# A change to a kernel

A Trainium2 kernel in raw Bass. Each change is traced through the code before it is run; then its result is given, and at the end why.

## The inputs

From the reference program:

~~~python
D_MODEL = 1024
BATCH = 1
SEQ = 256
DEPTH = 2
N_MIXERS = 4
HEAD_DIM = 64
N_HEADS = D_MODEL // HEAD_DIM
ROT_DIM = HEAD_DIM // 4
ROPE_THETA = 500000.0
Q_BLOCK = 128
DIL_CONFIGS = ((128, 1), (512, 4), (2048, 16))
N_HEADS_DIL = 8
DIL_GROUP_WIDTH = N_HEADS_DIL * HEAD_DIM
DIL_IN_WIDTH = len(DIL_CONFIGS) * 3 * DIL_GROUP_WIDTH
IDX_HEADS = 8
IDX_DIM = 64
TOPK_TOKENS = 256
DSA_IN_WIDTH = 3 * D_MODEL + IDX_HEADS * IDX_DIM + IDX_DIM + IDX_HEADS
MOBA_BLOCK = 256
MOBA_TOPK = 3
MOBA_Q_CHUNK = 32
D_FF = 4 * D_MODEL
PLE_DIM = 256
EPS = 1e-6
GRID_W = 64
CTX_LEN = 256
ROPE_THETA_2 = 10000.0
N_MOD = 6
MLA_HEADS = 8
MLA_NOPE = 64
MLA_ROPE = 32
MLA_V = 64
MLA_Q_RANK = 384
MLA_KV_RANK = 256
POOL_WINDOWS = (2, 4, 8, 16)
POOL_WIDTH = 512
POOL_GROUP = POOL_WIDTH // len(POOL_WINDOWS)
MIX0_IN = MLA_Q_RANK + MLA_KV_RANK + MLA_ROPE + POOL_WIDTH
MIX0_OUT = MLA_HEADS * MLA_V + POOL_WIDTH
GQA_HEADS = 8
GQA_KV_HEADS = 2
GQA_HEAD_DIM = 128
D_FF_2 = 2816
CONV_W = 3
def setup_inputs(seed=0):
    out = dict(first_inputs(seed))
    for name, value in second_inputs(seed + 1).items():
        if name != "x":
            out[name + "_2"] = value
    return out
def setup_inputs(seed=0):
    import zlib
    import numpy as np
    out = dict(_drawn_inputs(seed))
    spreads = {}
    factors = {'g_ple': 7.303,
     'ctx_2': 2.94,
     'b_mod_2': 2.848,
     'mla_g_q_2': 8.0,
     'mla_g_kv_2': 8.0,
     'pool_scale_2': 6.97,
     'gqa_g_q_2': 8.0,
     'gqa_g_k_2': 8.0,
     'ffn_conv_b_2': 8.0}
    for name, (base, spread) in spreads.items():
        noise = np.random.default_rng([zlib.crc32(name.encode()), seed]).standard_normal(out[name].shape)
        drawn = base * np.exp(spread * noise) if base else spread * noise
        out[name] = __import__('jax').numpy.asarray(drawn.astype(out[name].dtype))
    for name, factor in factors.items():
        out[name] = (out[name] * factor).astype(out[name].dtype)
    return out
~~~

## The kernel

This version passes the check below. Parts that the changes do not touch are left out, as marked.

~~~python
from contextlib import ExitStack
import concourse.bass as bass
import numpy as np
from concourse import mybir
F32 = mybir.dt.float32
F32R = mybir.dt.float32r
I32 = mybir.dt.int32
ALU = mybir.AluOpType
ACT = mybir.ActivationFunctionType
AX = mybir.AxisListType
P = 128
D = 1024
S = 256
# ... lines 14 to 29 left out
SPLIT = 3
# ... lines 31 to 74 left out
        self.noted, self.seen, self.count, self.engine, self.sems = noted, {}, {}, {}, {}
        self.last = {}
    def raised(self, engine, family, key=None, by=1):
# ... lines 78 to 86 left out
    def after(self, family, key=None):
# ... lines 88 to 91 left out
FAMILIES = """weights_high weights_low weights_used scalar_step vector_step
 group_read_s group_read_v operand_high operand_low stat_squares stat_summed rstd_ready
 normed moved rotated swapped scores weights_exp weights_normed turned turned_copied attended
 ple_done max_ready fail_ready fail_summed stick_weights masked mod_taken mod_added mod_rows mod_turned mod_kept gated_silu tiles_ready squares_folded half_moved first_tile modulated""".split()
def build(nc, A, out, noted, dry_stop=None):
    C = Counting(noted)
    with ExitStack() as ctx:
        for f in FAMILIES:
            C.sems[f] = ctx.enter_context(nc.semaphore(f))
        landed = [ctx.enter_context(nc.semaphore(f"landed{i}")) for i in range(RAW)]
        mod_landed = [ctx.enter_context(nc.semaphore(f"mod_landed{i}")) for i in range(5)]
        loaded = {n: ctx.enter_context(nc.semaphore(f"loaded_{n}")) for n in ("squares", "rows", "more_rows", "freq", "pos", "x", "ctx", "arena", "p")}
        stored = ctx.enter_context(nc.semaphore("stored"))
        def sb(name, shape, dt=F32):
            return ctx.enter_context(nc.sbuf_tensor(name, shape, dt))
# ... lines 107 to 110 left out
        whi = sb("whi", [P, SPLIT, SLOT], F32R)
        wlo = sb("wlo", [P, SPLIT, SLOT], F32R)
# ... lines 113 to 135 left out
        ps = ctx.enter_context(nc.psum_tensor("ps", [P, 8, 512], F32))
# ... lines 137 to 200 left out
        phases = []
        def linear(name, W, nk, cols, T, kind, mode="T", m=P, xin=("u", 0), kmax=8, tok0=0, k0=0, split=True, last=None):
# ... lines 203 to 223 left out
        for l in range(2):
# ... lines 225 to 236 left out
            else:
# ... lines 238 to 244 left out
                phase("softmax", what="dil")
                linear("dil_out", A["w_out_dil"][0], 4, pairs(0, D), S, "y")
            phases[-1].update(stat="y")
# ... lines 248 to 250 left out
            phases[-1].update(stat="y")
# ... lines 252 to 254 left out
        for l in range(2):
# ... lines 256 to 260 left out
            if l == 0:
# ... lines 262 to 269 left out
                phase("softmax", what="mla")
                linear("mix_out", A["mix0_w_out_2"][0], 8, pairs(0, D), T2, "gated", last=(0, 2))
                phases[-1].update(mod=(0, 2), stat="h")
            else:
# ... lines 274 to 276 left out
                linear("gqa_v", Wi, 8, pairs(D + 256, 256), T2, "v", mode="V")
                phase("softmax", what="gqa")
                linear("gqa_out", A["gqa_w_out_2"][0], 8, pairs(0, D), S, "gated")
                phases[-1].update(mod=(1, 2), stat="h")
# ... lines 281 to 290 left out
            phases[-1]["stat"] = "h"
        phase("final")
        if dry_stop is not None:
# ... lines 294 to 305 left out
        mla_i = max((i for i, p in enumerate(phases) if p.get("what") == "mla"), default=None)
        def jobs_at(name):
            return min((c["r"] for c in chunks if c["job"]["name"] == name), default=len(chunks))
        def unbroken(p, q):
# ... lines 310 to 314 left out
            return all(o["kind"] == "linear" and "stat" not in o and o["evac"] != "gate" for o in between)
# ... lines 316 to 322 left out
        free_at, early = 1, 0
        for ck in chunks:
            r, job = ck["r"], ck["job"]
            room = share.get(job["name"], 0)
            if (job.get("stat") or job["name"] == "stick_qk") and ck["g"] + 1 == len(job["groups"]):
# ... lines 328 to 332 left out
            while room > 0 and todo and r >= free_at and (todo[0][0]["i"] < 5) == (r < jobs_at("mix_p")):
                st, c, k = todo[0]
                n = len(mod_tiles)
                early += st["i"] < 5
                slot = n % 3 if st["i"] < 5 else 3 + (n - early) % 2
# ... lines 338 to 346 left out
                if not todo or todo[0][0] is not st:
# ... lines 348 to 352 left out
        assert not todo or dry_stop is not None
        splits = chunks
        for p in phases:
# ... lines 356 to 386 left out
            elif p["name"] in ("stick_out", "dil_out", "gqa_out"):
# ... lines 388 to 398 left out
            elif before["kind"] == "linear" and p["x"][0] == "u" and not before.get("stat"):
                p["barrier"] = False
        gi = 0
        for p in phases:
            if p["kind"] == "linear":
                for g in p["groups"]:
                    for c in g:
                        c["gi"] = gi
                    gi += 1
        def paired(p, g):
            if p["T"] != S or p["evac"] not in ("y", "relu2", "gated") or p["name"] == "dil_out":
                return False
            return not p.get("stat") or g + 1 < len(p["groups"])
        def first_order(p):
            return (4, 5, 6, 7, 0, 1, 2, 3) if p["name"] == "mix_out" else range(p["groups"][0][0]["kn"])
        taken_ahead = dict(stick_out=4, dil_out=2, mix_out=4, gqa_out=5)
        def tail(p, g):
            return bool(p.get("stat")) and g + 1 == len(p["groups"])
        def tail_square(p, j):
            return sq[:, 1, j * S:(j + 1) * S] if p["T"] == S else sq[:, j, :]
        VREADS = {"gate", "relu2", "y", "gated", "gated2", "conv", "poolw"}
        group_sem = {}
        for p in phases:
            if p["kind"] == "linear":
                for g in p["groups"]:
# ... lines 424 to 429 stand in the diff
            if p["kind"] != "linear" or phases[p["i"] + 1]["kind"] in ("linear", "final", "dump", "cnorm"):
                return [], []
            s = p["groups"][-1][-1]["s"]
            return [], [s + 2, s + SPLIT] if p["name"] in ("dil_out", "pool_w") else [s + SPLIT]
        def waiting_splits(i):
            if phases[i]["kind"] == "linear" or i + 1 >= len(phases) or phases[i + 1]["kind"] != "linear":
                return []
            while i >= 0 and phases[i]["kind"] != "linear":
                i -= 1
            return late_splits(phases[i])[1] if i >= 0 else []
        def second_chunk(i):
            if phases[i]["kind"] != "join":
                return None
            q = phases[i + 1] if phases[i + 1]["evac"] != "ple" else phases[i + 2]
            return q["groups"][1][0]["s"]
        def shared_tile(p, k):
# ... lines 446 to 461 left out
        pool_group = next((p["groups"][0][0]["gi"] for p in phases if p.get("evac") == "poolw"), None)
        latent_bank = next((p["groups"][0][0]["gi"] % 2 * 2 for p in phases if p.get("name") == "uv"), 0)
        entry_i = next((p["i"] for p in phases if p["kind"] == "entry"), None)
# ... lines 465 to 469 left out
        def context_step(p, g, j):
            if entry_i is None or p["i"] not in (entry_i - 1, entry_i - 4):
                return None
            return (p["i"] == entry_i - 1, g, j)
        def embedding_banks(p):
            b = (p["groups"][0][0]["gi"] % 2) * 2
# ... lines 476 to 495 left out
                return u2[:, :, off + k, tokens(p)]
            if name == "o":
                return o2[:, :, off + k, :]
            return hid2[:, :, (off + k) * S:(off + k + 1) * S]
        def half_sum(p, c):
            g = c["g"]
            if p["evac"] == "y":
                return y[:, 2 * g:2 * g + 2, 0:S]
            return work[:, c["gi"] % 2, :, 0:S]
        def halves_of(g):
            b = (g["gi"] % 2) * 2
            return ps[:, b:b + 2, 0:S], ps[:, b:b + 2, S:T2]
        def acc(g, T, cols=None):
            if g["job"]["evac"] == "qk1":
                return ps[:, g["gi"] % 2, :].rearrange("p (j c) -> p j c", j=2)
            b = (g["gi"] % 2) * 2
# ... lines 512 to 519 stand in the diff
                for pair in range(4):
                    for q in range(2):
                        for hd in (2 * pair, 2 * pair + 1):
                            nk = q + 1
                            o = (hd % 2) * 64
                            prod = []
                            for g in range(3):
                                prod.append((qk2[o:o + 64, g * 8 + hd // 2, q * P:(q + 1) * P],
                                             qk2[o:o + 64, g * 8 + 4 + hd // 2, 0:nk * P], g * nk * P))
                            vals = [v2[:, kt, g * 512 + hd * 64:g * 512 + hd * 64 + 64] for g in range(3) for kt in range(nk)]
                            units.append(dict(prod=prod, W=3 * nk * P, mask=(0 if q == 0 else 384), vals=vals,
                                              scale=HD ** -0.5, rows=(o, o + 64), pair=pair, q=q, opair=pair, col=q * P))
            if what == "mla":
                for pair in range(4):
                    for q in range(2):
                        for seg in (1, 0):
# ... lines 536 to 545 left out
            if what == "gqa":
# ... lines 547 to 579 left out
        def at(family, key=None):
            return C.sems[family], C.after(family, key)
# ... lines 582 to 584 left out
        block = ctx.enter_context(nc.Block())
# ... lines 586 to 631 left out
        def _(pe):
# ... lines 633 to 644 left out
            def context_sums(g):
                pe.wait_ge(*at("stat_squares", ("ctx", g)))
                for j in range(2):
                    last = mm(ps[:, 4, 0:S], ones, work[:, g % 2, j, :], g == 0 and j == 0, g == 3 and j == 1)
                last.then_inc(*up("stat_summed", ("ctx", g)))
            def entry_pe(p):
                cs = [grp[0] for grp in p["groups"]]
                def segment(c, sl, key, sums=False):
                    for k in range(KD):
                        if sums and k == 4:
                            square_sums(entry_i, 2)
                            square_sums(entry_i, 3)
                        pe.wait_ge(*at("operand_low", key(k)))
                        for j in range(2):
                            w = [b[:, c["s"] % SPLIT, k * c["C"] + j * P:k * c["C"] + (j + 1) * P] for b in (whi, wlo)]
                            o = ps[:, (c["gi"] % 2) * 2 + j, sl]
# ... lines 661 to 664 left out
                for n, c in enumerate(cs):
                    pe.wait_ge(*at(group_sem[c["gi"] - 2], ("group", c["gi"] - 2)))
                    pe.wait_ge(*at("weights_low", c["s"]))
                    segment(c, slice(S, T2), lambda k: ("ctx", k), sums=n == 1)
                for c in cs:
                    segment(c, slice(0, S), lambda k: (entry_i, k)).then_inc(*up("weights_used", c["s"]))
# ... lines 671 to 675 left out
            def root_turned(i):
                pe.wait_ge(*at("rstd_ready", i))
# ... lines 678 to 681 left out
            def swap_pending():
                while pending:
                    q, g = pending.pop()
                    tile, perm, _, _, r = rotation(q, g)
                    pe.wait_ge(*at("group_read_s", ("group", q["groups"][g][0]["gi"])))
                    if swaps[0] >= 2:
                        pe.wait_ge(*at("rotated", swaps[0] - 2))
                    if q["evac"] == "qg" and g == 0:
                        pe.wait_ge(*at("rstd_ready", ("head", swaps[0] - 1)))
# ... lines 691 to 703 left out
            def stick_scores(j):
                if j == 0:
                    for q in (0, 1):
                        pe.wait_ge(*at("turned_copied", ("ctx", q)))
# ... lines 708 to 710 left out
                if j % 2 == 0:
                    pe.wait_ge(*at("group_read_s", ("group", phases[stick_i - 2]["groups"][j + 1][0]["gi"])))
# ... lines 713 to 720 left out
            def last_values(t, k0, k1):
                c = phases[stick_i - 1]["groups"][0][0]
                if k0 == 0:
                    pe.wait_ge(*at(group_sem[c["gi"] - 2 + t], ("group", c["gi"] - 2 + t)))
                    pe.wait_ge(*at("weights_low", c["s"]))
                o = ps[:, (c["gi"] % 2) * 2 + t, 0:256]
                for k in range(k0, k1):
                    w = [b[:, c["s"] % SPLIT, k * 256:(k + 1) * 256] for b in (whi, wlo)]
# ... lines 729 to 734 left out
            def stick_fails(j, only=None):
                for hd in (2 * j, 2 * j + 1) if only is None else (2 * j + only,):
# ... lines 737 to 741 left out
            def stick_attend(j):
                if j == 0:
                    for q in (2, 3):
                        pe.wait_ge(*at("turned_copied", ("ctx", q)))
# ... lines 746 to 762 left out
            def out_ahead(p, ks):
                c, T = p["groups"][0][0], p["T"]
                order = first_order(p)
                for k in ks:
# ... lines 767 to 769 left out
                    for j in range(2):
                        w = [b[:, c["s"] % SPLIT, k * c["C"] + j * P:k * c["C"] + (j + 1) * P] for b in (whi, wlo)]
                        bank = ps[:, (c["gi"] % 2) * 2 + j, :]
# ... lines 773 to 785 left out
            def linear_pe(p):
                T = p["T"]
                idle(p.get("idle", 0))
                for g, grp in enumerate(p["groups"]):
                    for c in grp:
                        if p["evac"] == "gate" and c["first"] and g < 2:
                            pe.wait_ge(*at("moved", ("ple", p["i"] - 1, (c["gi"] % 2) * 2 + 1)))
                        elif c["first"] and c["gi"] >= 2:
                            pe.wait_ge(*at(group_sem[c["gi"] - 2], ("group", c["gi"] - 2)))
                        pe.wait_ge(*at("weights_low", c["s"]))
                        s = c["s"] % SPLIT
                        A_ = acc(c, T)
                        if p["mode"] == "T":
# ... lines 799 to 808 left out
                            for n, ((j, c0, m), k) in enumerate(steps):
# ... lines 810 to 814 left out
                                if paired(p, g):
                                    bank = ps[:, (c["gi"] % 2) * 2 + j, :]
# ... lines 817 to 825 left out
                                if tail(p, g) and j == 0 and en:
# ... lines 827 to 831 left out
                        else:
                            nt, C_ = T // P, c["C"]
                            for t in range(nt):
                                b, col = (t, 0) if nt == 2 else (t // 2, (t % 2) * 256)
                                o = ps[:, (c["gi"] % 2) * 2 + b, col:col + C_]
# ... lines 837 to 853 left out
                        step = context_step(p, g, grp.index(c))
                        if step in ((False, 2, 2), (False, 3, 0)):
                            context_sums(2 * (g - 2))
                            context_sums(2 * (g - 2) + 1)
                        if step == (True, 3, 0):
                            square_sums(entry_i, 0)
                            square_sums(entry_i, 1)
# ... lines 861 to 871 left out
                            last = pe.transpose(ps[:, 5, j * P:j * P + n], rows[0:n, j, :], ident[0:n, 0:n])
                        last.then_inc(*up("turned", "more_rows"))
                    if p["name"].startswith("ff_out") and g == 1:
                        pe.wait_ge(loaded["arena"], p["arena_value"])
                        for k in range(2):
                            for t in range(2):
                                last = pe.transpose(ps[:, 5, k * S + t * P:k * S + (t + 1) * P], pin[t][:, k * P:(k + 1) * P], ident)
                        last.then_inc(*up("turned", (p["i"], "p")))
                    if p["name"] == "dil_qk0" and g == 1:
                        root_turned(p["sums"])
                    if p["name"] == "dil_qk0" and g == 2:
                        pe.wait_ge(*at("turned_copied", (p["sums"], "root")))
                    swap_pending()
                    if rotation(p, g):
                        pending.append((p, g))
                if p["i"] + 1 == final_i:
# ... lines 888 to 893 stand in the diff
                        last = mm(ps[:, 4, 0:T], ones, tail_square(p, j), False, j == 1)
                    last.then_inc(*up("stat_summed", (p["i"], 3)))
                    if p["name"].startswith("ff_out"):
                        ple_pe(phases[p["i"] + 2], 1)
                        ple_pe(phases[p["i"] + 2], 0)
            def output_turned(k):
                pe.wait_ge(*at("normed" if k >= 6 else "moved", (final_i, k)))
                for t in range(2):
                    last = pe.transpose(ps[:, output_bank(t, k // 4), (k % 4) * P:(k % 4 + 1) * P], y[:, k, t * P:(t + 1) * P], ident)
                last.then_inc(*up("turned", (final_i, k)))
            def output_sums(p):
                pe.wait_ge(*at("squares_folded", (p["i"], 2)))
                for t in range(2):
                    mm(ps[:, 4, t:t + 1], rstd[:, t * P:(t + 1) * P], ones[:, 0:1], t == 0, False)
                for j in range(2):
                    pe.wait_ge(*at("stat_squares", (p["i"], "tile", j)))
# ... lines 910 to 914 left out
            def ple_pe(p, half):
# ... lines 916 to 920 left out
                pe.wait_ge(*at(group_sem[c["gi"] - before], ("group", c["gi"] - before)))
                s = c["s"] % SPLIT
# ... lines 923 to 933 left out
            def pool_pe(p):
# ... lines 935 to 937 left out
                pe.wait_ge(*at("rstd_ready", (latent_i, "kv")))
                s = c["s"] % SPLIT
# ... lines 940 to 947 left out
            def mod_products(r):
                st = mod_place.get(r)
                if st is None:
                    return
                pe.wait_ge(*at("mod_taken", ("set", st["i"])))
                for q in range(4):
                    a, unit = (q % 2, q // 2) if len(st["vecs"]) == 2 else (q // 2, q % 2)
                    last = mm(ps[32 * q:32 * q + 32, 7, :], unit_row[:, :], mod_sum(st, a)[:, 2 * unit:2 * unit + 2, :], True, True)
                last.then_inc(*up("mod_added", st["i"]))
            def mod_turn(r):
                st = mod_place.get(r)
                if st is None:
                    return
                pe.wait_ge(*at("mod_rows", st["i"]))
                for j in range(4):
                    last = pe.transpose(ps[:, 6, j * P:(j + 1) * P], modrow[:, j * P:(j + 1) * P], ident)
                last.then_inc(*up("mod_turned", st["i"]))
            def context_turned(q):
                if q == 0:
                    pe.wait_ge(loaded["ctx"], 16)
                for k in (2 * q, 2 * q + 1):
# ... lines 969 to 987 stand in the diff
                    for sem, value in ended(i):
                        pe.wait_ge(sem, value)
                if kind == "init":
                    pe.wait_ge(loaded["squares"], 16)
                    pe.wait_ge(loaded["x"], 16)
                    for g in range(4):
                        if g >= 3:
                            pe.wait_ge(*at("turned_copied", ("x", g - 3)))
                        for k in (2 * g, 2 * g + 1):
                            for t in range(2):
                                last = pe.transpose(ps[:, 1 + g % 3, (k % 2) * S + t * P:(k % 2) * S + (t + 1) * P], xin[:, t, k * P:(k + 1) * P], ident)
                        last.then_inc(*up("turned", ("x", g)))
                elif kind == "stats" and i == 1:
                    for g in range(4):
                        pe.wait_ge(*at("stat_squares", (i, g)))
                        for j in range(2):
# ... lines 1004 to 1021 left out
                elif kind == "stick":
# ... lines 1023 to 1030 left out
                    stick_fails(6, 1)
                    last_values(1, 2, 4)
                    stick_fails(7, 0)
                    last_values(1, 4, 8)
                    stick_fails(7, 1)
                    pe.wait_ge(*at("group_read_s", ("group", phases[i - 1]["groups"][0][0]["gi"])))
                    stick_attend(6)
                    pe.wait_ge(*at("stick_weights", (stick_i, 12)))
                    pe.wait_ge(*at("stick_weights", (stick_i, 13)))
                    out_ahead(phases[i + 1], (0,))
                    stick_attend(7)
                    out_ahead(phases[i + 1], (1, 2, 3))
                elif kind == "softmax":
                    units = softmax_units(p["what"])
                    wide = p["what"] == "dil"
                    bank_w = 384 if wide else 512
# ... lines 1047 to 1052 stand in the diff
                                pe.wait_ge(*at("max_ready", (i, n - 2)))
                            if not wide and n >= 4:
                                pe.wait_ge(*at("weights_exp", (i, n - 4)))
                        for j, (_, rhs, col) in enumerate(us[0]["prod"]):
                            width = rhs.shape[-1]
                            c0 = 0
                            while c0 < width:
                                w = min(width - c0, bank_w - (col + c0) % bank_w)
                                ends = j + 1 == len(us[0]["prod"]) and c0 + w == width
                                for u in us:
                                    n = u["n"]
                                    lhsT, rhs_, _ = u["prod"][j]
                                    bank = (n % 2) * 2 + (col + c0) // bank_w if wide else score_bank(p["what"], n)
                                    last = mm(ps[:, bank, (col + c0) % bank_w:(col + c0) % bank_w + w], lhsT, rhs_[:, c0:c0 + w], True, True)
                                    if ends:
                                        last.then_inc(*up("scores", (i, n)))
# ... lines 1069 to 1079 left out
                    def turn(u):
# ... lines 1081 to 1084 left out
                        if p["what"] == "mla" and n < 2:
# ... lines 1086 to 1092 left out
                    def attend(m):
# ... lines 1094 to 1096 left out
                        if p["what"] == "mla" and m in (0, 2):
                            pe.wait_ge(*at("group_read_v", ("pool", 2 + m // 2)))
                        if wide and m == 0:
                            pe.wait_ge(*at("group_read_s", ("group", phases[i - 1]["groups"][0][0]["gi"])))
# ... lines 1101 to 1109 left out
                    def last_values(k0, k1):
# ... lines 1111 to 1113 left out
                        for k in range(k0, k1):
                            w = [b[:, c["s"] % SPLIT, k * 256:(k + 1) * 256] for b in (whi, wlo)]
# ... lines 1116 to 1125 left out
                    ahead = dict(mla=2, dil=1, gqa=4)[p["what"]]
                    for m in range(ahead):
                        if p["what"] == "mla" and m == 1:
                            pool_pe(phases[i - 1])
                            second = phases[i - 2]["groups"][1][0]["gi"]
                            pe.wait_ge(*at(group_sem[second], ("group", second)))
# ... lines 1132 to 1135 left out
                    before_turn = dict(dil={7: (0,)}, mla={15: (5,)}, gqa={})[p["what"]]
                    behind_turn = dict(dil={7: (1,)}, mla={15: (6,)}, gqa={14: (0,), 15: (2,)})[p["what"]]
                    behind_attend = dict(dil={}, mla={13: (4,), 14: (7,)}, gqa={13: (1,), 14: (3, 4)})[p["what"]]
                    def banks_left():
                        for n in range(N - 4, N):
                            if wide and n % 2 * 2 == q["groups"][0][0]["gi"] % 2 * 2 and n >= N - 2:
                                pe.wait_ge(*at("max_ready", (i, n)))
                            if not wide and score_bank(p["what"], n) // 2 == q["groups"][0][0]["gi"] % 2:
# ... lines 1144 to 1148 left out
                    for m in range(M):
                        if p["what"] != "gqa" and m + ahead < M:
# ... lines 1151 to 1157 left out
                        if p["what"] == "gqa" and m + ahead < M:
# ... lines 1159 to 1165 left out
        def _(act):
# ... lines 1167 to 1170 left out
            def split_high(s):
# ... lines 1172 to 1176 left out
                if s >= SPLIT:
                    act.wait_ge(*at("weights_used", s - SPLIT))
                act.wait_ge(*own())
                nc.scalar.activation(whi[:, s % SPLIT, 0:n], raw[:, c["r"] % RAW, 0:n], ACT.Copy).then_inc(
# ... lines 1181 to 1209 left out
            def head_rstd_pending():
                while pending:
# ... lines 1212 to 1218 left out
                    nc.scalar.activation(dst, dst, ACT.Exp, scale=-0.5).then_inc(*up("rstd_ready", ("head", n)))
# ... lines 1220 to 1226 left out
            def squares_of(p, g):
                T, i = p["T"], p["i"]
                src = y if p["stat"] == "y" else h
                act.wait_ge(*at("group_read_v", ("group", p["groups"][g][0]["gi"])))
# ... lines 1231 to 1242 left out
            def last_tile(p, j):
# ... lines 1244 to 1246 left out
                if p["stat"] == "y":
# ... lines 1248 to 1252 left out
                    nc.scalar.activation(y[:, 6 + j, 0:S], tile, ACT.Copy, scale=gain(phases[i + 1], 6 + j)).then_inc(
                        *up("group_read_s", ("group", c["gi"])))
# ... lines 1255 to 1262 left out
            def rstd_of(i, T):
# ... lines 1264 to 1268 left out
                nc.scalar.activation(rstd[:, 0:T], lnv[:, 0:T], ACT.Exp, scale=-0.5).then_inc(
                    *up("rstd_ready", i))
# ... lines 1271 to 1273 left out
            def output_roots(i):
# ... lines 1275 to 1279 left out
                nc.scalar.activation(roots, roots, ACT.Exp, scale=-0.5).then_inc(*up("rstd_ready", i))
# ... lines 1281 to 1286 left out
            def context_squares(g):
                if g >= 2:
                    act.wait_ge(*at("stat_summed", ("ctx", g - 2)))
                act.wait_ge(*own())
                nc.scalar.activation(work[:, g % 2, :, :], h[:, 2 * g:2 * g + 2, S:T2], ACT.Square).then_inc(*up("stat_squares", ("ctx", g)))
            def context_root():
                act.wait_ge(*at("stat_summed", ("ctx", 3)))
# ... lines 1294 to 1296 left out
                nc.scalar.activation(rstd[:, S:T2], rstd[:, S:T2], ACT.Exp, scale=-0.5).then_inc(*up("rstd_ready", "ctx"))
            def modulated_high(k, s_):
                sl, key = slice(s_ * S, (s_ + 1) * S), ("ctx", k) if s_ else (entry_i, k)
# ... lines 1300 to 1304 left out
            def context_part(step):
                if step in ((False, 2, 0), (False, 2, 2)):
                    context_squares(step[2])
                    context_squares(step[2] + 1)
                elif step == (False, 3, 0):
# ... lines 1310 to 1312 left out
                elif step in ((True, 1, 0), (True, 2, 0)):
                    g = step[1] - 1
                    act.wait_ge(*at("tiles_ready", (entry_i - 1, g)))
                    residual_squares(entry_i, g)
# ... lines 1317 to 1321 left out
            def latent_root(name, n, bank, r):
# ... lines 1323 to 1326 left out
                nc.scalar.activation(r, lnv[:, :], ACT.Exp, scale=-0.5).then_inc(*up("rstd_ready", (latent_i, name)))
# ... lines 1328 to 1352 left out
            def gate_exp(p, g):
                e = ge[:, g % 2, :, :]
                act.wait_ge(*at("group_read_v", ("group", p["groups"][g][0]["gi"])))
# ... lines 1356 to 1367 left out
            def evac(p, grp):
                c = grp[0]
                T, kind, i, g = p["T"], p["evac"], p["i"], c["g"]
                key = ("group", c["gi"])
                A_ = acc(c, T)
                if kind in ("ple", "poolw") or tail(p, g):
# ... lines 1374 to 1390 left out
                elif kind == "v":
                    nt = T // P
                    C_ = c["C"]
                    src = ps[:, (c["gi"] % 2) * 2:(c["gi"] % 2) * 2 + 2, 0:C_ if nt == 2 else 512]
# ... lines 1395 to 1479 left out
            def context_copied(q):
                act.wait_ge(*at("turned", ("ctx", q)))
                act.wait_ge(*own())
                nc.scalar.activation(h[:, 2 * q:2 * q + 2, S:T2], ps[:, 4 + q, :].rearrange("p (k c) -> p k c", k=2), ACT.Copy).then_inc(
                    *up("turned_copied", ("ctx", q)))
            def mod_rows(r):
                st = mod_place.get(r)
                if st is None:
# ... lines 1488 to 1512 left out
            def stick_projections(p):
                for g, grp in enumerate(p["groups"]):
                    c = grp[0]
                    if g >= 1:
                        split_high(c["s"] - 1 + SPLIT)
# ... lines 1518 to 1529 left out
            for p in phases:
                kind, i = p["kind"], p["i"]
                early, late = late_splits(p)
# ... lines 1533 to 1540 left out
                if kind == "init":
# ... lines 1542 to 1551 left out
                    act.dma_start(xin[:, 2:4, :], A["ctx_2"][0].rearrange("(t p) d -> p t d", p=P)).then_inc(loaded["ctx"], 16)
# ... lines 1553 to 1558 left out
                elif kind == "stats":
# ... lines 1560 to 1580 left out
                    nc.scalar.activation(rstd[:, 0:p["T"]], lnv[:, 0:p["T"]], ACT.Exp, scale=-0.5).then_inc(
                        *up("rstd_ready", i))
# ... lines 1583 to 1586 left out
                elif kind == "apply":
# ... lines 1588 to 1603 left out
                    if i == 2:
                        for s in range(1, SPLIT):
                            split_high(s)
                elif kind == "linear":
# ... lines 1608 to 1613 left out
                    for grp in p["groups"] if p["name"] not in ("stick_qk", "stick_w", "dil_w") else ():
# ... lines 1615 to 1619 left out
                        if p.get("stat") and grp[0]["g"] >= 1:
# ... lines 1621 to 1628 left out
                        for c in grp[:-1]:
                            split_high(c["s"] + SPLIT)
# ... lines 1631 to 1635 left out
                        already = bool(pending) or (
                            (p["evac"] == "gate" or p["name"] == "uv" and grp[0]["g"] == 0) and grp[-1]["s"] + SPLIT not in early + late)
                        if (p["evac"] == "gate" or p["name"] == "uv") and already:
                            split_high(grp[-1]["s"] + SPLIT)
                        evac(p, grp)
                        if already and p["evac"] != "gate" and p["name"] != "uv":
                            split_high(grp[-1]["s"] + SPLIT)
# ... lines 1643 to 1650 left out
                        if not already and grp[-1]["s"] + SPLIT not in early + late:
                            split_high(grp[-1]["s"] + SPLIT)
# ... lines 1653 to 1660 left out
                    if p.get("stat"):
# ... lines 1662 to 1703 left out
                elif kind == "stick":
                    values = phases[i - 1]["groups"][0]
# ... lines 1706 to 1714 left out
                    evac(phases[i - 1], values)
# ... lines 1716 to 1718 left out
                    split_high(values[0]["s"] + SPLIT - 1)
                elif kind == "softmax":
                    units = softmax_units(p["what"])
                    N = len(units)
                    def exp_(u):
# ... lines 1724 to 1727 left out
                        if u["mask"] is not None:
                            src = pr[:, n % 4, 0:W]
                        else:
                            src = ps[:, score_bank(p["what"], n), 0:W]
# ... lines 1732 to 1734 left out
                        nc.scalar.activation(pr[:, n % 4, 0:W], src, ACT.Exp, scale=-1.0 if u["mask"] is not None else 1.0, bias=small[:, b:b + 1], accum_out=small[:, 4 + b:5 + b]).then_inc(
                            *up("weights_exp", (i, n)))
                    def copy_(u):
# ... lines 1738 to 1741 left out
                        if p["what"] == "dil":
# ... lines 1743 to 1752 left out
                    def last_values_copied():
                        c = phases[i - 1]["groups"][0][0]
                        act.wait_ge(*at("weights_used", c["s"]))
                        for t in range(2):
                            act.wait_ge(*own())
                            nc.scalar.activation(v2[:, t, 1280:1536], ps[:, 6 + t, S:2 * S], ACT.Copy, scale=small[:, 48 + t:49 + t]).then_inc(
                                *up("group_read_s", ("group", c["gi"]) if t else None))
# ... lines 1760 to 1766 left out
                    step, lag = (2, 1) if p["what"] == "mla" else (1, 3)
                    for u in units[0:step]:
                        exp_(u)
                        if p["what"] == "mla":
                            pool_high(i, u["n"])
                    for n in range(0, N, step):
                        for u in units[n + step:n + 2 * step]:
                            exp_(u)
                        if p["what"] == "mla" and n < 4:
                            pool_high(i, 2 + n // 2)
                        for u in units[n:n + step]:
                            copy_(u)
                        if p["what"] == "dil" and n == 2:
                            last_values_copied()
                        if n >= lag and units[n - lag]["ends"]:
                            high_(units[n - lag])
                    for u in units[N - lag:]:
# ... lines 1784 to 1796 left out
        def _(dve):
# ... lines 1798 to 1801 left out
            def split_low(s):
                if s >= len(splits):
                    return
                c = splits[s]
                n = c["kn"] * c["C"]
                dve.wait_ge(*at("weights_high", s))
                dve.wait_ge(*own())
                nc.vector.tensor_tensor(wlo[:, s % SPLIT, 0:n], raw[:, c["r"] % RAW, 0:n], whi[:, s % SPLIT, 0:n].bitcast(F32), ALU.subtract).then_inc(
                    *up("weights_low", s))
# ... lines 1811 to 1833 left out
            def evac(p, grp):
                c = grp[0]
                T, kind, i, g = p["T"], p["evac"], p["i"], c["g"]
                key = ("group", c["gi"])
# ... lines 1838 to 1845 left out
                if kind == "y" and not paired(p, g) and not tail(p, g):
# ... lines 1847 to 1849 left out
                elif kind == "relu2":
                    yy = y[:, 2 * (g % 2):2 * (g % 2) + 2, 0:S]
                    if g == 0:
                        dve.wait_ge(*at("rstd_ready", p["sums"]))
# ... lines 1854 to 1859 left out
                elif kind == "gate":
                    if g >= 1:
                        gated_embedding(p, g - 1)
                    if g == 0:
                        dve.wait_ge(*at("rstd_ready", p["sums"]))
# ... lines 1865 to 1867 left out
                elif kind in ("gated", "gated2") and tail(p, g):
# ... lines 1869 to 1926 left out
            def pool_low(t):
# ... lines 1928 to 1932 left out
                C.note("group_read_v", ("group", pool_group))
# ... lines 1934 to 1975 left out
            def rotate_pending():
                while pending:
# ... lines 1978 to 1983 left out
                    if q["evac"] in ("qg", "kg"):
                        t, rs = ((tile, y[:, swaps[0] % 2, :].rearrange("p (t c) -> p t c", t=2)) if q["evac"] == "qg"
                                 else (kg[:, :, :], y[:, 2:4, :]))
                        dve.wait_ge(*at("rstd_ready", ("head", swaps[0])))
# ... lines 1988 to 1990 left out
            def pool_windows(p):
                dve.wait_ge(loaded["arena"], p["arena_value"])
                dve.wait_ge(*at("group_read_s", ("group", p["groups"][0][0]["gi"] - 1)))
# ... lines 1994 to 2014 left out
            def fold_squares(p, g):
                T = p["T"]
                pair = [sq[:, g % 2, j * S:(j + 1) * S] if T == S else sq[:, j, :] for j in range(2)]
                total = rstd[:, 0:T]
                dve.wait_ge(*at("stat_squares", (p["i"], g)))
                if g >= 1:
                    dve.wait_ge(*own())
                    nc.vector.tensor_tensor(total, total, pair[0], ALU.add).then_inc(*up("vector_step"))
                dve.wait_ge(*own())
                nc.vector.tensor_tensor(total, pair[0] if g == 0 else total, pair[1], ALU.add).then_inc(
                    *up("squares_folded", (p["i"], g)))
            def latent_normed(k):
                name, r, row = ("q", rstd, ROW["mla_g_q"] + k) if k < 3 else ("kv", sq[:, 0, :], ROW["mla_g_kv"] + k - 3)
                dve.wait_ge(*at("rstd_ready", (latent_i, name)))
# ... lines 2029 to 2052 left out
            def entry_normed(k, s_):
                sl = slice(s_ * S, (s_ + 1) * S)
                dve.wait_ge(*at("rstd_ready", "ctx" if s_ else entry_i))
                dve.wait_ge(*own())
                nc.vector.tensor_tensor(y[:, k, sl], h[:, k, sl], rstd[:, sl], ALU.mult).then_inc(*up("normed", ("ctx", k) if s_ else (entry_i, k)))
            def entry_low(k, s_):
                sl, key = slice(s_ * S, (s_ + 1) * S), ("ctx", k) if s_ else (entry_i, k)
# ... lines 2060 to 2062 left out
            def context_part(step):
                if step == (False, 3, 0):
# ... lines 2065 to 2067 left out
                elif step == (False, 3, 1):
                    for k in range(2, 6):
                        entry_low(k, 1)
                elif step == (True, 1, 0):
                    entry_normed(0, 1)
                    entry_normed(1, 1)
                elif step == (True, 2, 0):
# ... lines 2075 to 2078 left out
            def mod_keep(r):
                st = mod_place.get(r)
                if st is None:
# ... lines 2082 to 2132 left out
            def stick_projections(p):
                for g, grp in enumerate(p["groups"]):
# ... lines 2135 to 2138 left out
                    if g >= 1:
                        split_low(c["s"] - 1 + SPLIT)
# ... lines 2141 to 2147 left out
            for p in phases:
                kind, i = p["kind"], p["i"]
                early, late = late_splits(p)
# ... lines 2151 to 2192 left out
                elif kind == "stats" and i == 1:
                    split_low(0)
                elif kind == "apply":
# ... lines 2196 to 2223 left out
                    if i == 2:
                        for s in range(1, SPLIT):
                            split_low(s)
# ... lines 2227 to 2233 left out
                elif kind in ("join", "scale"):
                    def scaled(g):
                        yy = y[:, 2 * g:2 * g + 2, 0:S]
                        if g == 3:
                            last = phases[i - 1]["groups"][-1][0]
                            dve.wait_ge(*at("group_read_s", ("group", last["gi"])))
# ... lines 2240 to 2251 left out
                    if kind == "join":
                        dve.wait_ge(*at("rstd_ready", i - 1))
# ... lines 2254 to 2259 left out
                            added(g)
                        residual_low(6)
                        residual_low(7)
                    else:
                        for k in range(4):
                            residual_low(k)
                        gated_embedding(phases[i - 1], 3)
                        for k in range(4, 8):
                            residual_low(k)
                elif kind == "linear":
                    if p["name"] == "stick_v":
                        conditioning()
                    if p["name"] == "stick_qk":
                        stick_projections(p)
                    for grp in p["groups"] if p["name"] not in ("stick_qk", "stick_w", "dil_w") else ():
                        if p["mode"] == "V":
# ... lines 2276 to 2295 stand in the diff
                            mod_scaled(grp[-1]["r"])
                        if p["name"] == "dil_qk0" and g == 1:
                            dve.wait_ge(*at("rstd_ready", p["sums"]))
                            for turn in (cos1, sin1):
                                dve.wait_ge(*own())
                                nc.vector.tensor_tensor(turn, turn, rstd[:, 0:S], ALU.mult).then_inc(*up("vector_step"))
                        if p["evac"] == "gate":
                            context_part(context_step(p, g, 0))
                        if p["evac"] == "mixc" and g == 0:
                            pool_windows(p)
                        if p["evac"] == "mixc" and g == 1:
                            latent_part(p, 2)
                        if p["evac"] == "uq":
                            rotate_pending()
                            latent_part(p, g)
                        if p["name"].startswith("ff_out") and g == 2:
# ... lines 2312 to 2329 left out
                elif kind == "stick":
# ... lines 2331 to 2344 left out
                    split_low(phases[i - 1]["groups"][0][0]["s"] + SPLIT - 1)
                elif kind == "softmax":
                    units = softmax_units(p["what"])
                    N = len(units)
                    def max_(u):
# ... lines 2350 to 2353 left out
                        if u["mask"] is not None:
# ... lines 2355 to 2364 left out
                        else:
                            dve.wait_ge(*own())
                            nc.vector.tensor_reduce(small[:, b:b + 1], ps[:, score_bank(p["what"], n), 0:W], AX.X, ALU.max, negate=True).then_inc(*up("max_ready", (i, n)))
                    def norm_(u):
                        n, W, b = u["n"], u["W"], u["n"] % 4
                        dve.wait_ge(*at("weights_exp", (i, n)))
                        dve.wait_ge(*own())
                        nc.vector.reciprocal(small[:, 12 + b:13 + b], small[:, 4 + b:5 + b]).then_inc(*up("vector_step"))
                        dve.wait_ge(*own())
                        nc.vector.tensor_scalar(pr[:, n % 4, 0:W], pr[:, n % 4, 0:W], small[:, 12 + b:13 + b], None, ALU.mult).then_inc(
                            *up("weights_normed", (i, n)))
                    def low_(u):
                        t0 = u["col"] - u["q"] * P
                        dve.wait_ge(*at("operand_high", (i, u["pair"])))
                        dve.wait_ge(*own())
                        nc.vector.tensor_tensor(ul[:, u["opair"], t0:t0 + S], ps[:, 6 + u["pair"] % 2, 0:S], uh[:, u["opair"], t0:t0 + S].bitcast(F32), ALU.subtract).then_inc(
# ... lines 2381 to 2387 stand in the diff
                        for u in units[0:step]:
                            norm_(u)
                            pool_low(u["n"])
                    turned_first = lambda n: p["what"] == "dil" and n % 4 == 1
                    for n in range(0, N, step):
                        for u in units[n + step:n + 2 * step] if not turned_first(n) else ():
                            max_(u)
                        for u in units[n:n + step] if p["what"] != "mla" or n else ():
                            norm_(u)
                        if step == 2 and n >= lag and units[n - lag]["ends"]:
                            low_(units[n - lag])
                        if p["what"] == "mla" and n < 4:
                            pool_low(2 + n // 2)
                        if turned_first(n):
                            max_(units[n + 1])
                        if step == 1 and n >= lag and units[n - lag]["ends"]:
                            low_(units[n - lag])
                    for u in units[N - lag:]:
                        if u["ends"]:
                            low_(u)
                elif kind == "final":
                    dve.wait_ge(*at("rstd_ready", i - 1))
# ... lines 2410 to 2415 left out
                for s in waiting_splits(i):
                    split_low(s)
# ... lines 2418 to 2434 left out
~~~

## The check

Each version is built for the chip and then run in the instruction-level simulator with its race detector on. The run must end, and the outputs must be finite and agree with the reference within bounds. A version can fail by a data race, a semaphore race, a deadlock, NaN or inf, wrong values, a read of memory that it has not written, or a refusal by the build. The simulator fills memory that was never written with NaN and refuses most reads of bytes that still belong to an earlier tile. The race detector takes semaphore waits and drains, with what follows from them, as order. Queue order serves between TensorE's matmuls and transposes, except in the row-tile case below; on another engine it does not order a compute instruction's write after an earlier compute instruction's read, whatever the distance. It also counts as data races, when nothing orders them, two engines on one PSUM bank and 32-partition quadrant, reads included; two matmuls from different row tiles of one tiling mode into one bank and quadrant; and two Pool instructions in which different Q7 cores both read or both write the same 16 partitions, the cores being counted from each operand's start partition. A wait on an engine's compute instruction covers its earlier compute instructions. Most reads of SBUF or PSUM bytes last written under another tensor's name are refused, padding included.

## Change 1, to the kernel above

~~~diff
--- before.py
+++ after.py
@@ -424,6 +424,10 @@
                     group_sem[g[0]["gi"]] = "group_read_v" if p["evac"] in VREADS else "group_read_s"
                 if p.get("stat") == "y":
                     group_sem[p["groups"][-1][0]["gi"]] = "group_read_s"
+        def behind_tail(p):
+            if p["kind"] != "linear" or not p.get("stat") or len(p["groups"][-1]) > 1:
+                return []
+            return [g[-1]["s"] + SPLIT for g in p["groups"][1 if p["name"] == "dil_out" else 2:3]]
         def late_splits(p):
             if p["kind"] == "linear" and p["name"] == "uv":
                 return [], [p["groups"][-1][-1]["s"] + SPLIT]
@@ -512,8 +516,9 @@
             return ps[:, b:b + 2, 0:T]
         def segs(T):
             return [(s, slice(s * S, (s + 1) * S)) for s in range(T // S)]
+        grouped_bank = max([2 - p["groups"][0][0]["gi"] % 2 * 2 for p in phases if p.get("name") == "gqa_v"], default=0)
         def score_bank(what, n):
-            return (n + (latent_bank if what == "mla" else 0)) % 4
+            return (n + (latent_bank if what == "mla" else grouped_bank)) % 4
         def softmax_units(what):
             units = []
             if what == "dil":
@@ -888,6 +893,8 @@
                     output_sums(p)
                 elif p.get("stat"):
                     pe.wait_ge(*at("squares_folded", (p["i"], 2)))
+                    if entry_i is not None and p["i"] == entry_i - 4:
+                        pe.wait_ge(*at("rstd_ready", "ctx"))
                     mm(ps[:, 4, 0:T], ones, rstd[:, 0:T], True, False)
                     for j in range(2):
                         pe.wait_ge(*at("stat_squares", (p["i"], "tile", j)))
@@ -969,19 +976,19 @@
                     for t in range(2):
                         last = pe.transpose(ps[:, 4 + q, (k % 2) * S + t * P:(k % 2) * S + (t + 1) * P], xin[:, 2 + t, k * P:(k + 1) * P], ident)
                 last.then_inc(*up("turned", ("ctx", q)))
-            def last_linear(i):
+            def last_linear(i, what):
                 if swaps[0]:
                     pe.wait_ge(*at("rotated", swaps[0] - 1))
                 latent = phases[i - 1]["evac"] == "poolw"
                 p = phases[i - 2] if latent or phases[i - 1]["name"] == "dil_w" else phases[i - 1]
-                for grp in p["groups"][0:1] if latent else p["groups"][-2:]:
+                for grp in p["groups"][0:1] if latent else p["groups"][-2:] if what != "gqa" else ():
                         pe.wait_ge(*at(group_sem[grp[0]["gi"]], ("group", grp[0]["gi"])))
             for p in phases:
                 kind, i = p["kind"], p["i"]
                 if kind not in ("linear", "cnorm"):
                     swap_pending()
                 if kind == "softmax":
-                    last_linear(i)
+                    last_linear(i, p["what"])
                 elif kind == "stick":
                     pass
                 elif kind not in ("apply", "join", "scale", "entry", "cnorm"):
@@ -1047,6 +1054,9 @@
                     heads_of = 2 if p["what"] != "gqa" else 1
                     def scores(m):
                         us = units[m * heads_of:(m + 1) * heads_of]
+                        if p["what"] == "gqa" and m == 2:
+                            values = phases[i - 1]["groups"][0][0]["gi"]
+                            pe.wait_ge(*at(group_sem[values], ("group", values)))
                         for u in us:
                             n = u["n"]
                             if wide and n >= 2:
@@ -2276,20 +2286,25 @@
                             rotate_pending()
                         if p["evac"] == "gated2" and tail(p, grp[0]["g"]):
                             first_half_added(p, grp[0]["g"])
+                        if tail(p, grp[0]["g"]) and len(grp) > 1:
+                            fold_squares(p, grp[0]["g"] - 1)
                         for c in grp[:-1]:
                             split_low(c["s"] + SPLIT)
                             mod_keep(c["r"] - 3)
                             mod_scaled(c["r"])
                             context_part(context_step(p, c["g"], grp.index(c)))
                         g = grp[0]["g"]
-                        if tail(p, g):
+                        if tail(p, g) and len(grp) == 1:
                             fold_squares(p, g - 1)
                         evac(p, grp)
+                        for s in behind_tail(p) if tail(p, g) else ():
+                            if s not in early + late:
+                                split_low(s)
                         if p["evac"] == "qg":
                             turn_ahead()
                         if p.get("stat") and 1 <= g and not tail(p, g):
                             fold_squares(p, g - 1)
-                        if grp[-1]["s"] + SPLIT not in early + late:
+                        if grp[-1]["s"] + SPLIT not in early + late + behind_tail(p):
                             split_low(grp[-1]["s"] + SPLIT)
                         mod_keep(grp[-1]["r"] - 3)
                         if p["evac"] != "qk2":
@@ -2381,7 +2396,7 @@
                             *up("operand_low", (i, u["pair"])))
                     if units[0]["mask"] is not None:
                         dve.wait_ge(loaded["arena"], p["arena_value"])
-                    step, lag = (2, 3) if p["what"] == "mla" else (1, 4)
+                    step, lag = (2, 3) if p["what"] == "mla" else (1, 5)
                     for u in units[0:step]:
                         max_(u)
                     if p["what"] == "mla":
~~~

### Trace

1. Hunks in diff order.
 - `behind_tail(p)`: new list of low-split indices.
 - `grouped_bank`: rotates the gqa score banks within PSUM banks 0-3.
 - PE, tail sums: new wait on `rstd_ready` "ctx" before writing bank 4.
 - `last_linear`: for gqa, drops the wait on the evacuation of the values group.
 - `scores(m)`: for gqa, adds that wait at m == 2.
 - DVE linear loop: `fold_squares` moves ahead of the chunk splits in a multi-chunk tail. Some `split_low` calls move behind the tail evac (`wlo`, `weights_low`).
 - DVE softmax: lag 4 becomes 5 for dil and gqa (`ul`, banks 6 and 7).

2. Is every low split still issued exactly once? Take dil_out with single-chunk groups s0..s0+3, so the last chunk is s = s0+3. `behind_tail` gives groups 1 and 2, hence s0+4 = s+1 and s0+5 = s+2. `late_splits` gives `[s + 2, s + SPLIT]`. Group 0 splits s0+3 normally, group 1 skips s+1, group 2 skips s+2, and the tail emits s+1 after `evac`, leaving s+2 and s+3 late. For stick_out, mix_out and gqa_out the slice is `2:3`, giving s+2 only, emitted after the tail unless late. Order stays ascending and no index is lost or doubled.

3. Can the tail wait for a deferred split? The tail chunk is s0+3, split after group 0. The deferred ones belong to later phases, because the function returns `[]` when the last group has several chunks. The `wlo` slot of s+1 is that of s-2. `split_low` waits for `weights_high`, and `split_high` itself waits for `weights_used` of s-SPLIT, so the overwrite remains ordered. The DMA lines that recycle `raw` are left out. Printed PE tail code needs only `squares_folded`, `stat_squares` and its own chunk, so no cycle shows.

4. Does the earlier fold deadlock a multi-chunk tail? Let its chunks be a..a+3. Group 2 already emitted low splits through a+2. `fold_squares(p, 2)` waits for `stat_squares` of group 2, which ACT produces under `if p.get("stat") and grp[0]["g"] >= 1`, printed ahead of its `for c in grp[:-1]` splits. Even if ACT first split a+3 to a+5, those need only chunks a to a+2 used, whose low halves exist. No cycle. The fold reads `sq[:, 0]` when T is S and writes `rstd[:, 0:T]`; the context root occupies `rstd[:, S:T2]`, disjoint for phase entry_i-4, whose T is S.

5. What did the old place of the fold order? The context sums sit in `ps[:, 4, 0:S]`, and ACT's `context_root` reads them after `stat_summed` ("ctx", 3). The tail then writes `ps[:, 4, 0:T]`. A fold ahead of the DVE context part no longer implies that the root was read. The new line `pe.wait_ge(*at("rstd_ready", "ctx"))` stands directly before the first tail matmul, and the final Exp of `context_root` raises it after the read. PE issues the last context sums at step (False, 3, 0), earlier in the same group, so the producer is reachable. The bank conflict closes there.

6. Bank arithmetic for gqa. Let the values group be G. If G is even it holds banks 0 and 1, and `grouped_bank` is 2, so n = 0,1,2,3 use banks 2,3,0,1. If G is odd it holds 2 and 3, and n = 0..3 use 0,1,2,3. In both cases m = 0,1 avoid the values banks, and m = 2 waits for `group_sem[values]` before the first reuse. A `heads_of` of 1 makes m equal n.

7. Who guards the other pair, last held by G-1? Old code was covered by waiting on the later ACT evac of G. Now `swap_pending()` matters: by the end of gqa_v's group it handles the preceding rotating group and waits `group_read_s` of that group's gi. The declaration lines before gqa_v are left out, but the DVE branch for `("qg", "kg")` with `kg` shows keys being rotated, and `last_linear` still waits for the last `rotated`. That rotation reads the tile ACT evacuated. Thus G-1 is read before score 0 when it is a rotated group, as the flow suggests.

8. Are the values in `vg` ready for attend? `ahead` is 4, so scores(0..3) precede any attend, and scores(2) carries the values wait. This covers all four token tiles, since the group's semaphore is raised at its end on ACT. DVE `max_` of n = 0 reads a bank of the opposite pair from ACT's evac, so no same-bank read pair arises.

9. End of gqa: N = 16. gqa_out's first group G+1 uses banks 2,3 for even G, which are now n = 12,13. `banks_left` evaluates `score_bank(p["what"], n)`, so it selects those. Its second group uses banks 0,1, read by n = 14,15. PE transposes weights 14 and 15, normalised by DVE only after `weights_exp`, before leaving the phase. Both ACT and DVE reads are therefore over.

10. Lag 5 in gqa. With two units per head, pair p ends at n = 2p+1 and `low_` runs at n = 2p+6, after `max_(2p+7)` and `norm_(2p+6)`. Bank 6 + p%2 is reused at attend 2p+4. Before it, PE has issued scores at least through 2p+7, which is enough. exp 2p+6 sits on ACT after copy 2p+5-1 = 2p+4, whose turn precedes that attend. The boundary holds. The last pairs: pair 5 ends at 11 = N-5, picked up by `units[N - lag:]`; pair 4 is handled at n = 14, needing only `norm_(14)` and `max_(15)`.

11. Lag 5 in dil. Pair p ends at 4p+3, and `low_` runs at n = 4p+8 after `max_(4p+9)` and `norm_(4p+8)`. Reuse comes at attend m = 2p+4, and scores(2p+4), units 4p+8 and 4p+9, were issued at m = 2p+3. scores(2p+5) waits `max_ready` up to 4p+9, and `max_(4p+9)` stands before `low_`. Out-ahead k = 1 at m = 7 needs pair 1, lowered at n = 12. Pairs 0 to 2 are covered at n = 8 and 12 and by the tail range 11..15, which also catches pair 3. No cycle.

12. Weighing. No operand changes engine or memory; only order and bank numbers do. The riskiest new accesses are score 0 into the pair held by G-1, closed by `swap_pending`'s `group_read_s` wait, and the boundary of step 10, closed by scores 2p+7 being issued earlier. The residue lies in left-out DMA, attend and declaration lines. The forecast is a pass.

Verdict before the run: it passes the check (chance of passing: 80 in 100).

### Result

The version passed the check. It also gave the right result on a Trainium2 chip.

## Why change 1 passed

A near version failed with a data race:

~~~text
PsumBankConflict: PSUM bank conflict (core 0): PE WRITE(ps) and the earlier Activation READ(ps) both use PSUM bank 4, partitions 0-31, and nothing orders them: the earlier instruction is Activation instruction #549 and engine PE is only synchronized with Activation instructions through #548.
Prior Instruction I-12961 : ACT Activation wait:S[weights_high]>=108 out=[dt.float32@rstd_set+256:[[512, 128], [1, 256]]] in=[dt.float32@ps_set+2048:[[4096, 128], [1, 256]], dt.float32@small_set+40:[[64, 128], [1, 1]], 0.0009765625, 0] func=ActivationFunctionType.Ln  update:S[scalar_step]++1
[cut]
~~~

From that version to this one:

~~~diff
--- before.py
+++ after.py
@@ -894,4 +894,6 @@
                 elif p.get("stat"):
                     pe.wait_ge(*at("squares_folded", (p["i"], 2)))
+                    if entry_i is not None and p["i"] == entry_i - 4:
+                        pe.wait_ge(*at("rstd_ready", "ctx"))
                     mm(ps[:, 4, 0:T], ones, rstd[:, 0:T], True, False)
                     for j in range(2):
~~~

The fragile place is PSUM bank 4 at the tail of phase `entry_i - 4`. `context_sums` leaves the context sums in `ps[:, 4, 0:S]`, and ACT's `context_root` reads them with an Ln. The tail then starts with `mm(ps[:, 4, 0:T], ones, rstd[:, 0:T], True, False)`.

The kernel before the change ran `fold_squares` after the DVE chunk loop with its `context_part` calls. PE's wait on `squares_folded` therefore probably implied that the root had been read; the deciding body at `(False, 3, 0)` is left out. Folding first in a multi-chunk tail removes that order.

`pe.wait_ge(*at("rstd_ready", "ctx"))` restores it. The Exp that raises this semaphore follows the Ln on ACT, and a wait on an engine's compute instruction covers its earlier compute instructions. PE issues the last context sums after the first tail chunk, so the wait can be met.

The near version lacks only this wait. Its message names the PE write of `ps` in bank 4 and ACT's Ln from `ps_set+2048` (4 × 512) into `rstd_set+256`, which is `rstd[:, S:T2]`. PE was synchronized only through #548, and the read is #549.

The deciding rule, that two engines on one bank and quadrant must be ordered, comes from the check and the message. The Trainium skill's PSUM page describes the same collision on the chip.

The trace in hindsight. Step 5 decided it: it named the lost implication, the bank 4 read and the wait that replaces it. Step 3 says "Printed PE tail code needs only `squares_folded`, `stat_squares` and its own chunk"; the printed tail also waits for `rstd_ready` "ctx" in phase `entry_i - 4`. Step 12 ranks score 0 and the lag boundary as riskiest, while the near run failed at step 5's place.

The recounted splits, banks and lag boundaries (`max_(2p+7)`, low at 4p+8) hold. Step 3 rests on left-out DMA lines, step 4 on ACT's left-out body, step 7 on a guessed phase order, and steps 10 and 11 on left-out attend waits. The pass settles those doubts for this build; a larger lag was not run.

To carry over. When a wait-bearing step such as `fold_squares` moves earlier on one engine, list what other engines inferred from its semaphore, above all reads of a PSUM bank about to be rewritten, and find the explicit wait that now carries each.
